# A change to a kernel

A Trainium2 kernel in Tile. Each change is traced through the code before it is run; then its result is given, and at the end why.

## The inputs

From the reference program:

~~~python
D_MODEL = 1024
BATCH = 1
SEQ = 512
DEPTH = 1
HEAD_DIM = 64
MIX_WIDTH = D_MODEL
FOX_WIDTH = MIX_WIDTH // 2
SB_WIDTH = MIX_WIDTH - FOX_WIDTH
N_FOX_HEADS = FOX_WIDTH // HEAD_DIM
N_SB_HEADS = SB_WIDTH // HEAD_DIM
IN_PROJ_WIDTH = 3 * FOX_WIDTH + 3 * SB_WIDTH + N_FOX_HEADS
Q_BLOCK = 128
N_MEM = 256
N_XATTN_HEADS = 4
XATTN_HEAD_DIM = D_MODEL // N_XATTN_HEADS
N_GROUPS = 4
EXPERTS_PER_GROUP = 4
N_EXPERTS = N_GROUPS * EXPERTS_PER_GROUP
TOP_K_IN_GROUP = 2
D_FF_EXPERT = D_MODEL // 4
EPS = 1e-6
kernel_name = "hymba_fox_stickbreak_hmoe_layer"
_drawn_inputs = setup_inputs
def setup_inputs(seed: int = 0) -> dict:
    key = jax.random.key(seed)
    ks = jax.random.split(key, 24)
    f32 = jnp.float32
    nrm = lambda k, shape, scale: jax.random.normal(k, shape, f32) * scale
    gain = lambda k, shape: 1.0 + 0.02 * jax.random.normal(k, shape, f32)
    L = DEPTH
    return {
        "x": jax.random.normal(ks[0], (BATCH, SEQ, D_MODEL), f32),
        "mem": jax.random.normal(ks[1], (BATCH, N_MEM, D_MODEL), f32),
        "norm_mix": gain(ks[2], (L, D_MODEL)),
        "w_in": nrm(ks[3], (L, D_MODEL, IN_PROJ_WIDTH), D_MODEL ** -0.5),
        "b_forget": 3.0 + 0.5 * jax.random.normal(ks[4], (L, N_FOX_HEADS), f32),
        "norm_fox_out": gain(ks[5], (L, FOX_WIDTH)),
        "norm_sb_out": gain(ks[6], (L, SB_WIDTH)),
        "w_out": nrm(ks[7], (L, MIX_WIDTH, D_MODEL), MIX_WIDTH ** -0.5),
        "norm_xattn": gain(ks[8], (L, D_MODEL)),
        "norm_mem": gain(ks[9], (L, D_MODEL)),
        "w_xq": nrm(ks[10], (L, D_MODEL, D_MODEL), D_MODEL ** -0.5),
        "w_xkv": nrm(ks[11], (L, D_MODEL, 2 * D_MODEL), D_MODEL ** -0.5),
        "w_xo": nrm(ks[12], (L, D_MODEL, D_MODEL), D_MODEL ** -0.5),
        "norm_ffn": gain(ks[13], (L, D_MODEL)),
        "w_router_group": nrm(ks[14], (L, D_MODEL, N_GROUPS), D_MODEL ** -0.5),
        "b_router_group": nrm(ks[15], (L, N_GROUPS), 0.01),
        "w_router_expert": nrm(ks[16], (L, D_MODEL, N_EXPERTS), D_MODEL ** -0.5),
        "b_router_expert": nrm(ks[17], (L, N_EXPERTS), 0.01),
        "w_exp_gate": nrm(ks[18], (L, N_EXPERTS, D_MODEL, D_FF_EXPERT), D_MODEL ** -0.5),
        "w_exp_up": nrm(ks[19], (L, N_EXPERTS, D_MODEL, D_FF_EXPERT), D_MODEL ** -0.5),
        "w_exp_down": nrm(ks[20], (L, N_EXPERTS, D_FF_EXPERT, D_MODEL), D_FF_EXPERT ** -0.5),
        "norm_final": gain(ks[21], (D_MODEL,)),
    }
def setup_inputs(seed=0):
    import zlib
    import numpy as np
    out = dict(_drawn_inputs(seed))
    spreads = {}
    factors = {'norm_fox_out': 3.122,
     'norm_sb_out': 3.081,
     'norm_xattn': 8.0,
     'norm_mem': 8.0,
     'norm_ffn': 2.87,
     'b_router_group': 64.0,
     'b_router_expert': 6.866,
     'norm_final': 7.56}
    for name, (base, spread) in spreads.items():
        noise = np.random.default_rng([zlib.crc32(name.encode()), seed]).standard_normal(out[name].shape)
        drawn = base * np.exp(spread * noise) if base else spread * noise
        out[name] = __import__('jax').numpy.asarray(drawn.astype(out[name].dtype))
    for name, factor in factors.items():
        out[name] = (out[name] * factor).astype(out[name].dtype)
    return out
~~~

## The kernel

This version passes the check below. Parts that the changes do not touch are left out, as marked.

~~~python
import itertools
from contextlib import ExitStack
import numpy as np
import concourse.bass as bass
import concourse.tile as tile
from concourse import mybir
from concourse.bass import ds
from concourse.masks import make_identity
F32 = mybir.dt.float32
F32R = mybir.dt.float32r
BF = mybir.dt.bfloat16
I32 = mybir.dt.int32
AF = mybir.ActivationFunctionType
OP = mybir.AluOpType
AX = mybir.AxisListType
PSUM = bass.MemoryType.PSUM
DRAM = bass.MemoryType.DRAM
S = 512
D = 1024
NT = 4
KT = 8
M = 256
HD = 64
NH = 8
XH = 4
NE = 16
FF = 256
CAP = 128
EPS = 1e-6
NEG = -1e30
LATE = NE - 2
def layer(ctx, tc, a, out, dbg=None):
# ... lines 33 to 41 left out
    def pool(c, name, bufs=1, space=None, side=None):
        kw = dict(name=name, bufs=bufs, reuse_waits="tile")
        if space is not None:
            kw["space"] = space
        if side is not None:
            kw["side"] = side
        return c.enter_context(tc.tile_pool(**kw))
# ... lines 49 to 53 left out
    W = {}
    def ring(**kinds):
        for kind, ps in kinds.items():
            W[kind] = itertools.cycle([(p, n) for p, n in ps for _ in range(n)])
    def wtile(kind, shape, dt):
        p, n = next(W[kind])
        return p.tile([128] + shape, dt, name=kind, bufs=n)
    def wload(src, shape):
        raw = wtile("w", shape, F32)
        o = 0
        for s in src:
            n = s.shape[-1]
            nc.sync.dma_start(raw[:, :, o:o + n], s)
            o += n
        return raw
    def wsplit(raw, shape):
        h = wtile("wh", shape, F32R)
        l = wtile("wl", shape, F32R)
        nc.scalar.copy(h, raw)
        nc.vector.tensor_sub(l, raw, h)
        return h, l
    def wget(src, shape):
        return wsplit(wload([src], shape), shape)
    def kmaj(w, cols):
        return w[:, cols].rearrange("(k p) c -> p k c", p=128)
    def rstd_of(ss, width):
        v = small.tile([128, 1], F32, name="rv")
        y = small.tile([128, 1], F32, name="ry")
        t = small.tile([128, 1], F32, name="rt")
        r = small.tile([128, 1], F32, name="rr")
        nc.scalar.activation(y, ss, AF.Ln, bias=eps, scale=1.0 / width)
        nc.scalar.activation(y, y, AF.Exp, scale=-0.5)
        nc.vector.tensor_scalar(v, ss, -0.5 / width, -0.5 * EPS, op0=OP.mult, op1=OP.add)
        nc.vector.scalar_tensor_tensor(t, y, y, v, op0=OP.mult, op1=OP.mult)
        nc.vector.scalar_tensor_tensor(r, t, 1.5, y, op0=OP.add, op1=OP.mult)
        return r
    def rms(wk, src, gain, dst, width):
        junk = wk.tile([128, D], BF, name="junk", bufs=1)
        ss = small.tile([128, 1], F32, name="ss")
        nc.scalar.activation(junk[:, :width], src, AF.Square, accum_out=ss)
        r = rstd_of(ss, width)
        nc.vector.scalar_tensor_tensor(dst, src, r, gain, op0=OP.mult, op1=OP.mult)
    def gain_bc(p, vec, width, bufs):
        g = p.tile([128, width], F32, name="gain", bufs=bufs)
        nc.gpsimd.dma_start(g, vec.partition_broadcast(128))
        return g
    def to_fm(ps, src, dh, dl, off, nk=8, k0=0):
        for half in range(nk // 4):
            pt = next(ps) if hasattr(ps, "__next__") else ps.tile([128, 4, 128], F32, name="tr")
            for j in range(4):
                k = half * 4 + j
                nc.tensor.transpose(pt[:, j, :], src[:, k * 128:(k + 1) * 128], ident)
            sl = (slice(None), slice(k0 + half * 4, k0 + half * 4 + 4), slice(off, off + 128))
            last = (nc.scalar.copy(dh[sl], pt), nc.vector.tensor_sub(dl[sl], pt, dh[sl]))
        return last
    def mm3(o, lhs, rhs, start, stop):
        (lh, ll), (rh, rl) = lhs, rhs
        nc.tensor.matmul(o, lh, rh, start=start, stop=False)
        nc.tensor.matmul(o, lh, rl, start=False, stop=False)
        nc.tensor.matmul(o, ll, rh, start=False, stop=stop)
    nc.scalar.preload_act_table_set("natural_log_exp_and_others")
    ident = consts.tile([128, 128], F32, name="ident")
    make_identity(nc, ident)
    eps = consts.tile([128, 1], F32, name="eps")
    nc.vector.memset(eps, EPS)
    identb = consts.tile([128, 128], BF, name="identb")
    nc.vector.tensor_copy(identb, ident)
    def affine(t, pattern, op, fill, base, cm):
        nc.gpsimd.affine_select(out=t, in_=t, pattern=pattern, compare_op=op,
                                fill=fill, base=base, channel_multiplier=cm)
    mark("ph1const")
    HO = hop.tile([128, NT, D], F32, name="HO")
# ... lines 126 to 130 left out
    negc = pc.tile([128, 128], BF, name="negc")
    nc.gpsimd.memset(negc, 0.0)
    affine(negc, [[1, 128]], OP.is_ge, NEG, 0, -1)
    negs = pc.tile([128, 128], BF, name="negs")
    nc.gpsimd.memset(negs, 0.0)
    affine(negs, [[1, 128]], OP.is_gt, NEG, 0, -1)
    tuneg = pc.tile([128, 512], F32, name="tuneg")
    nc.gpsimd.memset(tuneg, -1.0)
    affine(tuneg[:, 384:], [[-1, 128]], OP.is_ge, 0.0, 0, 1)
    one2 = pc.tile([2, S], F32, name="one2")
    nc.gpsimd.memset(one2, 1.0)
    vp = pool(c1, "vp", side="right")
    V = vp.tile([128, NT, D], F32, name="V")
    ps1 = ExitStack()
    pj = pool(ps1, "pj", bufs=2, space=PSUM)
    trp = pool(ps1, "trp", bufs=1, space=PSUM)
    zp = pool(ps1, "zp", bufs=1, space=PSUM)
    lgp = pool(ps1, "lgp", bufs=1, space=PSUM)
# ... lines 149 to 151 left out
    mh = mp.tile([128, KT, M], F32R, name="mh")
    ml = mp.tile([128, KT, M], F32R, name="ml")
    cu = ExitStack()
    up = pool(cu, "up", side="left")
    uh = up.tile([128, KT, S], F32R, name="uh")
    ul = up.tile([128, KT, S], F32R, name="ul")
    def three():
        while True:
            for p, n in ((trp, "tr"), (lgp, "lg"), (op_, "o4")):
                yield p.tile([128, 4, 128], F32, name=n)
    mark("norm")
    crow = pc.tile([64, S], F32R, name="crow")
    def forget(ff):
        fe = nw.tile([128, NT, 8], F32, name="fe", bufs=1)
# ... lines 166 to 168 left out
        lf = nw.tile([128, NT, 64], F32, name="lf", bufs=1)
# ... lines 170 to 172 left out
        cps = zp.tile([64, S], F32, name="Z", bufs=3)
# ... lines 174 to 176 left out
        ctmp = nw.tile([64, S], F32R, name="ctmp", bufs=1)
# ... lines 178 to 180 left out
    def v_load(g, c, only=None):
        lo = g * 1536 + 1024 + c * 256
        extra = g == 0 and c == 0
        raws = []
        for kh in (range(2) if only is None else (only,)):
            rows = w_in[kh * 512:(kh + 1) * 512, :].rearrange("(k p) c -> p k c", p=128)
            srcs = [rows[:, :, lo:lo + 256]] + ([rows[:, :, 3072:3080]] if extra else [])
            raws.append(wload(srcs, [4, 264 if extra else 256]))
        return raws
    def v_split(raws):
        return [wsplit(raw, list(raw.shape[1:])) for raw in raws]
    def v_tile(g, c, ws, t, ff=None):
        n = 264 if ff else 256
        tl = slice(t * 128, (t + 1) * 128)
        vps = pj.tile([128, n], F32, name="pj")
        for k in range(KT):
            h, l = ws[k // 4]
            mm3(vps, (uh[:, k, tl], ul[:, k, tl]), (h[:, k % 4, :], l[:, k % 4, :]),
                k == 0, k == KT - 1)
        nc.scalar.copy(V[:, t, g * 512 + c * 256:g * 512 + c * 256 + 256], vps[:, 0:256])
        if ff:
            nc.vector.tensor_add(ff[0][:, t, :], vps[:, 256:264], ff[1])
    def v_proj(g, c):
        extra = g == 0 and c == 0
        raws = v_load(g, c)
        with ExitStack() as after:
            for r in (done if extra else ()):
                after.enter_context(tc.issue_after(r.ins))
            ws = v_split(raws)
        if extra:
            bf = nw.tile([128, 8], F32, name="bf", bufs=1)
            nc.gpsimd.dma_start(bf, a["b_forget"][0].partition_broadcast(128))
            ff = nw.tile([128, NT, 8], F32, name="ff", bufs=1)
        for t in range(NT):
            v_tile(g, c, ws, t, (ff, bf) if extra else None)
        if extra:
            forget(ff)
    def qk_proj(g, p):
        res = []
        for which in range(2):
            lo = g * 1536 + which * 512 + p * 128
            h, l = wget(kmaj(w_in, slice(lo, lo + 128)), [KT, 128])
            ps = pj.tile([128, S], F32, name="pj")
            for k in range(KT):
                mm3(ps, (h[:, k, :], l[:, k, :]), (uh[:, k, :], ul[:, k, :]), k == 0, k == KT - 1)
            th = qk.tile([128, S], F32R, name="th", bufs=2)
            tl = qk.tile([128, S], F32R, name="tl", bufs=2)
            if which == 0:
                nc.scalar.activation(th, ps, AF.Copy, scale=0.125)
                nc.vector.scalar_tensor_tensor(tl, ps, 0.125, th, op0=OP.mult, op1=OP.subtract)
            else:
                nc.scalar.copy(th, ps)
                nc.vector.tensor_sub(tl, ps, th)
# ... lines 234 to 236 left out
        for hh in range(2):
            P = slice(hh * 64, hh * 64 + 64)
            QQ = qk.tile([128, S], F32R, name="QQ", bufs=6)
            KH = qk.tile([128, S], F32R, name="KH", bufs=6)
            parts = [(QQ, 0, qh[P, :]), (QQ, 64, ql[P, :]), (KH, 0, kh[P, :]), (KH, 64, kh[P, :])]
            if g:
                KL = qk.tile([128, S], F32R, name="KL", bufs=3)
                parts += [(KL, 0, kl[P, :]), (KL, 64, kl[P, :])]
                heads.append(((QQ, QQ), (KH, KL)))
            else:
                h = 2 * p + hh
                QX = qk.tile([66, S], F32R, name="QX", bufs=3)
                KX = qk.tile([66, S], F32R, name="KX", bufs=3)
# ... lines 250 to 252 left out
            for dst, o, src in parts:
                n = src.shape[0]
                src = src if src.dtype == F32 else src.bitcast(F32)
                nc.sync.dma_start(dst[o:o + n, :].bitcast(F32), src)
        return heads
    def av(o, i, pT, vcol):
        for s in range(i, NT):
            nc.tensor.matmul(o, pT[:, s - i, :], V[:, s, vcol:vcol + HD], start=s == i, stop=s == NT - 1)
    def transposed(p, w, copy):
        pt = trp.tile([128, NT, 128], F32, name="tr")
        for s in range(w // 128):
            nc.tensor.transpose(pt[:, s, :], p[:, s * 128:(s + 1) * 128], ident)
        pT = wk.tile([128, NT, 128], F32, name="pT", bufs=3)
        copy(pT[:, :w // 128, :], pt[:, :w // 128, :])
        return pT
    def fox_head(h, ops):
        Q, K = ops
        for i in range(NT):
# ... lines 271 to 273 left out
            lg = lgp.tile([128, S], F32, name="lg")
# ... lines 275 to 277 left out
            nm = small.tile([128, 1], F32, name="nm")
            nc.vector.reduce_max(nm, lg[:, :w], axis=AX.X, negate=True)
            p = wk.tile([128, S], F32, name="p", bufs=2)
            sm = small.tile([128, 1], F32, name="sm")
            nc.scalar.activation(p[:, :w], lg[:, :w], AF.Exp, bias=nm, scale=1.0, accum_out=sm)
            rs = small.tile([128, 1], F32, name="rs")
            nc.vector.reciprocal(rs, sm)
            pT = transposed(p, w, nc.vector.tensor_copy)
            o4 = op_.tile([128, HD], F32, name="o4")
            av(o4, i, pT, h * HD)
            nc.scalar.activation(HO[:, i, h * HD:(h + 1) * HD], o4, AF.Copy, scale=rs)
    def exp(o, src):
        nc.scalar.activation(o, src, AF.Exp)
    def sb_head(h, ops):
        Q, K = ops
        o4 = op_.tile([128, NT, HD], F32, name="o4")
        for blocks in ((0,), (1, 3), (2,)):
            z = zp.tile([128, 512], F32, name="Z", bufs=3)
# ... lines 296 to 305 left out
            e = wk.tile([128, 512], F32, name="sa", bufs=6)
# ... lines 307 to 310 left out
            c = wk.tile([128, 512], F32, name="sa", bufs=6)
# ... lines 312 to 325 left out
    g_mix = nw.tile([128, D], F32, name="gain", bufs=2)
# ... lines 327 to 332 left out
    for t in range(NT):
        if t:
            rms(nw, xts[t], g_mix, xts[t], D)
        else:
            junk = nw.tile([128, D], BF, name="junk", bufs=1)
            sh = small.tile([128, 2], F32, name="ssf")
            ss = small.tile([128, 1], F32, name="ss")
# ... lines 340 to 360 left out
    g_mem = nw.tile([128, D], F32, name="gain", bufs=2)
    nc.sync.dma_start(g_mem, a["norm_mem"][0].partition_broadcast(128))
    for t in range(2):
        xt = nw.tile([128, D], F32, name="mt", bufs=2)
# ... lines 365 to 389 left out
    kh_ = kmp.tile([128, KT, M], F32R, name="kmh")
    kl_ = kmp.tile([128, KT, M], F32R, name="kml")
    vm = kmp.tile([128, 2, D], F32, name="vm")
    for j2 in range(4):
        kps = pj.tile([128, 2, M], F32, name="pj")
# ... lines 395 to 403 left out
    def xv_weights(c):
        lo = D + c * 256
        return [wget(w_xkv[kh * 512:(kh + 1) * 512, lo:lo + 256].rearrange("(k p) c -> p k c", p=128), [4, 256])
                for kh in range(2)]
    def xv_proj(c, ws, ps, nm):
        vps = ps.tile([128, 2, 256], F32, name=nm)
        for t in range(2):
            tl = slice(t * 128, (t + 1) * 128)
            for k in range(KT):
                h, l = ws[k // 4]
                mm3(vps[:, t, :], (mh[:, k, tl], ml[:, k, tl]),
                    (h[:, k % 4, :], l[:, k % 4, :]), k == 0, k == KT - 1)
        nc.scalar.copy(vm[:, :, c * 256:(c + 1) * 256], vps)
# ... lines 417 to 422 left out
    pj = pool(ps2, "pj2", bufs=2, space=PSUM)
    trp = pool(ps2, "trp2", bufs=2, space=PSUM)
    lgp = pool(ps2, "lgp2", bufs=2, space=PSUM)
    wp2 = pool(cw, "wp2", side="right")
# ... lines 427 to 431 left out
    def fm_pair(p):
        return (p.tile([128, KT, S], F32R, name="fmh", bufs=1),
                p.tile([128, KT, S], F32R, name="fml", bufs=1))
    def token_major_proj(lhs, w, finish, then, ahead=None):
        lh, ll = lhs
        def unit(nh, kc):
            cs = slice(nh * 512, nh * 512 + 512)
            return wget(w[kc * 256:(kc + 1) * 256, cs].rearrange("(k p) c -> p k c", p=128), [2, 512])
        def mms(ps, t, kc, hl):
            h, l = hl
            tl = slice(t * 128, (t + 1) * 128)
            for kk in range(2):
                k = kc * 2 + kk
                mm3(ps, (lh[:, k, tl], ll[:, k, tl]), (h[:, kk, :], l[:, kk, :]), k == 0, k == KT - 1)
        pss = [pj.tile([128, 512], F32, name="pj" + "ab"[t % 2]) for t in range(NT)]
# ... lines 447 to 455 left out
        for t in range(NT):
            ps = pj.tile([128, 512], F32, name="pja")
# ... lines 458 to 463 left out
    g_mx = nw.tile([128, D], F32, name="gain", bufs=1)
    nc.gpsimd.dma_start(g_mx[:, 0:512], a["norm_fox_out"][0].partition_broadcast(128))
    nc.gpsimd.dma_start(g_mx[:, 512:1024], a["norm_sb_out"][0].partition_broadcast(128))
    for t in range(NT):
        u = fma.tile([128, D], F32, name="u", bufs=2)
        rms(nw, HO[:, t, 0:512], g_mx[:, 0:512], u[:, 0:512], 512)
        rms(nw, HO[:, t, 512:1024], g_mx[:, 512:1024], u[:, 512:1024], 512)
        to_fm(trp, u, mx[0], mx[1], t * 128)
    xv_proj(1, ws, lgp, "lg")
    def add_x(t, cs, ps):
        xr = fma.tile([128, 512], F32, name="xr", bufs=2)
        nc.sync.dma_start(xr, x2[t * 128:(t + 1) * 128, cs])
        nc.vector.tensor_add(HO[:, t, cs], ps, xr)
    ux = fm_pair(fmb)
    g_xa = gain_bc(nw, a["norm_xattn"][0], D, 1)
    def norm_xattn(t):
        u = fma.tile([128, D], F32, name="u", bufs=2)
        rms(nw, HO[:, t, :], g_xa, u, D)
        to_fm(trp, u, ux[0], ux[1], t * 128)
    mark("outproj")
    token_major_proj(mx, w_out, add_x, norm_xattn)
# ... lines 485 to 490 left out
    def look(h2, t):
        tl = slice(t * 128, (t + 1) * 128)
        lg = lgp.tile([128, 2, M], F32, name="lg")
# ... lines 494 to 498 left out
        nm = small.tile([128, 2], F32, name="nm2")
        nc.vector.reduce_max(nm, lg, axis=AX.X, negate=True)
        p = fma.tile([128, 2, M], F32, name="xp", bufs=2)
        sm = small.tile([128, 2], F32, name="sm2")
# ... lines 503 to 505 left out
        rs = small.tile([128, 2], F32, name="rs2")
# ... lines 507 to 509 left out
    def gathered(h2, t, p):
        tl = slice(t * 128, (t + 1) * 128)
        pt = trp.tile([128, 2, 2, 128], F32, name="tr")
# ... lines 513 to 515 left out
        pT = fma.tile([128, 2, 2, 128], F32, name="xpT", bufs=2)
        nc.vector.tensor_copy(pT, pt)
        ops = trp.tile([128, 4, 128], F32, name="tr")
# ... lines 519 to 529 left out
    for j in range(KT):
# ... lines 531 to 533 left out
        ps = pj.tile([128, S], F32, name="pj" + "ab"[j % 2])
# ... lines 535 to 549 left out
    NPRE = NEP + 3
    def esplit(raw, n):
        return wsplit(raw, [2, 512] if n % 6 < 4 else [1, D])
    def eslot(n, shape, dt):
        r = n % (NPRE + NEP2)
        p, bufs = (ep, NEP) if r < NEP else (wp, 3) if r < NPRE else (ep2[0], NEP2)
        return p.tile([128] + shape, dt, name="w", bufs=bufs)
    spare = iter(range(6 * NE, 12 * NE))
    def etile(shape, dt=F32):
        return eslot(next(spare), shape, dt)
    def eunit(n):
        e, u = divmod(n, 6)
        if u < 4:
# ... lines 563 to 565 left out
            shape = [2, 512]
        else:
            src = [a["w_exp_down"][0, e][(u - 4) * 128:(u - 3) * 128, :].unsqueeze(1)]
            shape = [1, D]
# ... lines 570 to 577 left out
    T = dram.tile([S, D], F32, name="T")
    Y = dram.tile([LATE * CAP + 1, D], F32, name="Y")
    G = dram.tile([S, NE], F32, name="G")
    zero8 = rt.tile([128, 8], F32, name="zero8")
    nc.gpsimd.memset(zero8, 0.0)
    nc.gpsimd.dma_start(Y[LATE * CAP:, :].rearrange("o (p c) -> (o p) c", p=128), zero8)
    grow = nw.tile([KT, 128], F32, name="gain", bufs=1)
    nc.gpsimd.dma_start(grow, a["norm_ffn"][0].rearrange("(k p) -> k p", p=128))
    gps = lgp.tile([128, KT], F32, name="lg")
    nc.tensor.transpose(gps, grow, ident[0:KT, 0:KT])
    gT = rp.tile([128, KT], F32, name="gT")
    nc.vector.tensor_copy(gT, gps)
    wr = rt.tile([128, KT, 20], F32, name="wr")
# ... lines 591 to 593 left out
    wra = rt.tile([128, KT, 64], F32R, name="wra")
    wrb = rt.tile([128, KT, 64], F32R, name="wrb")
# ... lines 596 to 601 left out
    both = rt.tile([64, 20], F32, name="both")
# ... lines 603 to 605 left out
    br = rt.tile([128, 20], F32, name="br")
    nc.gpsimd.dma_start(br[:, 0:4], a["b_router_group"][0].partition_broadcast(128))
    nc.gpsimd.dma_start(br[:, 4:20], a["b_router_expert"][0].partition_broadcast(128))
    R = rp.tile([128, NT, 20], F32, name="R")
    def rtile(shape, name, dt=F32):
        return rp.tile([128] + shape, dt, name=name)
    before = rt.tile([128, 4, 2, 4], F32, name="before")
# ... lines 613 to 615 left out
    picks = rt.tile([128, 5, 4], F32, name="picks")
# ... lines 617 to 621 left out
    iop = rp.tile([128, CAP], BF, name="iop")
    nc.gpsimd.iota(iop, pattern=[[1, CAP]], base=1, channel_multiplier=0,
                   allow_small_or_imprecise_dtypes=True)
    tokc = rp.tile([128, NT, 2], BF, name="tokc")
# ... lines 626 to 636 left out
    A = rtile([NT, NE], "A", BF)
    posm = rtile([NT, NE], "posm")
    rps = lgp.tile([64, NT, 128], F32, name="lg")
    def router_half(t, half):
        cs = slice(half * 512, half * 512 + 512)
        th = rt.tile([128, 4, 128], F32R, name="tfh", bufs=2)
        tl = rt.tile([128, 4, 128], F32R, name="tfl", bufs=2)
        to_fm(trp, HO[:, t, cs], th, tl, 0, nk=4)
        junk = nw.tile([128, D], BF, name="junk", bufs=1)
        nc.scalar.activation(junk[:, 0:512], HO[:, t, cs], AF.Square, accum_out=ss2[:, t, half:half + 1])
# ... lines 647 to 652 left out
    pps = lgp.tile([128, NT + 1, NE], F32, name="lg")
    pick = rt.tile([128, NT, CAP], F32, name="pick")
    def small_tile(w, name):
        return small.tile([128, w], F32, name=name)
    def route(t):
        rT = rt.tile([64, 128], F32, name="rT", bufs=2)
        W["rT"] = nc.scalar.copy(rT, rps[:, t, :])
        ss = small_tile(1, "ss")
        nc.vector.tensor_add(ss, ss2[:, t, 0:1], ss2[:, t, 1:2])
        r = rstd_of(ss, D)
        pt = trp.tile([128, 20], F32, name="tr")
        nc.tensor.matmul(pt, rT, both, start=True, stop=True)
        nc.vector.scalar_tensor_tensor(R[:, t, :], pt, r, br, op0=OP.mult, op1=OP.add)
        x = R[:, t, :].rearrange("p (s j) -> p s j", s=5)
        xi = x.unsqueeze(3).to_broadcast([128, 5, 4, 4])
        xj = x.unsqueeze(2).to_broadcast([128, 5, 4, 4])
        beat = rt.tile([128, 5, 4, 2, 4], F32, name="beat", bufs=2)
# ... lines 670 to 675 left out
        q = rt.tile([128, 5, 4], F32, name="q", bufs=2)
# ... lines 677 to 685 left out
        u = rt.tile([128, D], F32, name="un", bufs=1)
        nc.vector.scalar_tensor_tensor(u, HO[:, t, :], r, g_ff, op0=OP.mult, op1=OP.mult)
        nc.sync.dma_start(T[t * 128:(t + 1) * 128, :], u)
        W["pick"] = nc.vector.tensor_scalar(pick[:, t, :], iop, posm[:, t, 0:1], r, op0=OP.is_equal, op1=OP.mult)
    def picked(t):
        for k in range(KT):
            nc.tensor.matmul(xs[k // 4][:, k % 4, :], HO[:, t, k * 128:(k + 1) * 128], pick[:, t, :],
                             start=t == 0 and k % 4 == 0, stop=t == NT - 1, skip_group_check=True)
    def add_h(t, cs, ps):
        nc.vector.tensor_add(HO[:, t, cs], ps, HO[:, t, cs])
        router_half(t, cs.start // 512)
    pre = []
    def ahead():
        pre.extend(eunit(n) for n in range(NEP))
# ... lines 700 to 702 left out
    xs = [pj.tile([128, 4, 128], F32, name="pjb") for _ in range(2)]
# ... lines 704 to 708 left out
    cnt = rp.tile([128, NE], F32, name="cnt")
    nc.vector.tensor_copy(cnt, pps[:, NT, :])
    def token_lists(psp, nm, lo, hi):
        cols = range(lo, hi)
        ips = psp.tile([128, len(cols), 5], F32, name=nm)
        for n, c in enumerate(cols):
            oh = rp.tile([128, NT, CAP], BF, name="oh", bufs=2)
            for t in range(NT):
                nc.vector.tensor_scalar(oh[:, t, :], iop, posm[:, t, c:c + 1], None, op0=OP.is_equal)
                rhs = tokc[:, t, :] if c < LATE else tokw[:, t, c - LATE, :]
                nc.tensor.matmul(ips[:, n, 0:rhs.shape[-1]], oh[:, t, :], rhs, start=t == 0,
                                 stop=t == NT - 1)
        s = rp.tile([128, len(cols)], F32, name="lists", bufs=2)
        nc.vector.reduce_sum(s, ips[:, :, 0:2], axis=AX.X)
        done = nc.vector.tensor_copy(idx[:, lo:hi], s)
        if lo >= LATE:
            n = slice(lo - LATE, lo - LATE + 1)
            nc.vector.tensor_scalar(lidx[:, n], s, 1.0, None, op0=OP.add)
            nc.vector.reduce_sum(lw[:, n], ips[:, :, 2:5], axis=AX.X)
        return done
    tokw = rp.tile([128, NT, NE - LATE, 5], BF, name="tokw")
    lidx = rp.tile([128, NE - LATE], F32, name="lidx")
    lw = rp.tile([128, NE - LATE], F32, name="lw")
    idx = rp.tile([128, NE], I32, name="idx")
    cnti = rp.tile([128, NE + 1], I32, name="cnti")
    slots, places = [], []
    w1 = rp.tile([128, NT], F32, name="w1")
    w2 = rp.tile([128, NT], F32, name="w2")
    oh1 = rtile([NT, NE], "oh1")
    oh2 = rtile([NT, NE], "oh2")
    def gate_weights():
        gm = rtile([NT], "gm")
        nc.vector.reduce_max(gm, R[:, :, 0:4], axis=AX.X)
        nc.vector.scalar_tensor_tensor(oh1, rank[:, :, 1:5, :].rearrange("p t g e -> p t (g e)"), 0.0, A,
                                       op0=OP.is_equal, op1=OP.mult)
        ge = rtile([NT, 4], "ge")
        nc.vector.tensor_sub(ge, R[:, :, 0:4], gm.unsqueeze(2).to_broadcast([128, NT, 4]))
        nc.scalar.activation(ge, ge, AF.Exp)
        gs = rtile([NT], "gs")
        nc.vector.reduce_sum(gs, ge, axis=AX.X)
        gv = rtile([NT], "gv")
        nc.vector.reciprocal(gv, gs)
        nc.vector.tensor_sub(oh2, A, oh1)
        dm = rtile([NT], "dm")
        dl = rtile([NT, NE], "dl")
        nc.vector.tensor_sub(dl, oh2, oh1)
        nc.vector.tensor_mul(dl, dl, R[:, :, 4:20])
        nc.vector.reduce_sum(dm, dl, axis=AX.X)
        nc.scalar.activation(dm, dm, AF.Exp)
        dn = rtile([NT], "dn")
        nc.vector.tensor_scalar(dn, dm, 1.0, None, op0=OP.add)
        nc.vector.reciprocal(dn, dn)
        nc.vector.tensor_mul(w1, gv, dn)
        nc.vector.tensor_mul(w2, w1, dm)
        gate = [rtile([NT, NE], f"gate{n}") for n in range(2)]
        for x, oh, w in ((gate[0], oh1, w1), (gate[1], oh2, w2)):
            nc.vector.tensor_mul(x, oh, w.unsqueeze(2).to_broadcast([128, NT, NE]))
        nc.vector.tensor_add(gate[0], gate[0], gate[1])
        nc.sync.dma_start(G.rearrange("(t p) e -> p t e", p=128), gate[0])
        for n in range(NE - LATE):
            nc.vector.tensor_copy(tokw[:, :, n, 0:2], tokc)
        lt = gate[0][:, :, LATE:]
        for n in range(2, 5):
            nc.vector.tensor_copy(tokw[:, :, :, n], lt)
            if n < 4:
                nc.vector.tensor_sub(gate[1][:, :, LATE:], lt, tokw[:, :, :, n])
                lt = gate[1][:, :, LATE:]
    def slot_numbers():
        for n, oh in enumerate((oh1, oh2)):
            sl = rtile([NT, NE], "sl")
            pv = rtile([NT], f"pv{n}")
            ev = rtile([NT], f"ev{n}")
            nc.vector.tensor_mul(sl, posm, oh)
            nc.vector.reduce_sum(pv, sl, axis=AX.X)
            nc.vector.tensor_scalar(pv, pv, -1.0, None, op0=OP.add)
            nc.vector.tensor_mul(sl, oh, ebase.unsqueeze(1).to_broadcast([128, NT, NE]))
            nc.vector.reduce_sum(ev, sl, axis=AX.X)
            ok = rtile([NT], f"ok{n}")
            nc.vector.tensor_scalar(ok, pv, float(CAP), None, op0=OP.is_lt)
            nc.vector.scalar_tensor_tensor(ok, ev, float(LATE * CAP), ok, op0=OP.is_lt, op1=OP.mult)
            sf = rtile([NT], f"sf{n}")
            nc.vector.tensor_add(sf, pv, ev)
            nc.vector.scalar_tensor_tensor(sf, sf, float(-LATE * CAP), ok, op0=OP.add, op1=OP.mult)
            nc.vector.tensor_scalar(sf, sf, float(LATE * CAP), None, op0=OP.add)
            si = rp.tile([128, NT], I32, name=f"slot{n}")
            nc.vector.tensor_copy(si, sf)
            slots.append(si)
            places.append((pv, ev))
        cmax = rp.tile([128, 1], F32, name="cmax")
        nc.vector.reduce_max(cmax, cnt, axis=AX.X)
        nc.vector.tensor_copy(cnti[:, 0:NE], cnt)
        nc.vector.tensor_copy(cnti[:, NE:NE + 1], cmax)
    mark("lists")
    token_lists(lgp, "lg", 0, 1)
    c2.close()
    c3 = ExitStack()
    ep2[0] = pool(c3, "ep2", side="right")
    xp = pool(c3, "xp", side="right")
    def xtiles():
        return [xp.tile([128, KT, 128], F32R, name=n, bufs=2) for n in ("xh", "xl")]
    x = xtiles()
    xf = xp.tile([128, KT, 128], F32, name="y", bufs=2)
    for half in range(2):
        ks = slice(half * 4, half * 4 + 4)
        nc.vector.tensor_mul(xf[:, ks, :], xs[half], gT[:, ks].unsqueeze(2).to_broadcast([128, 4, 128]))
        nc.scalar.copy(x[0][:, ks, :], xf[:, ks, :])
        W["xl"] = nc.vector.tensor_sub(x[1][:, ks, :], xf[:, ks, :], x[0][:, ks, :])
    ps2.close()
    def overflow():
        Y2 = dram.tile([NE * 3 * CAP, D], F32, name="Y2")
        P2 = dram.tile([NE * 128, NT], F32, name="P2")
        wg = a["w_exp_gate"][0].rearrange("e d f -> (e d) f")
        wu = a["w_exp_up"][0].rearrange("e d f -> (e d) f")
        wd = a["w_exp_down"][0].rearrange("e f d -> (e f) d")
        most = nc.values_load(cnti[0:1, NE:NE + 1], min_val=0, max_val=S)
        with tc.If(most > CAP), ExitStack() as co:
            xo = pool(co, "xo", side="right")
            ps = pool(co, "ops", bufs=2, space=PSUM)
            zero = xo.tile([128, D], F32, name="zero")
            nc.vector.memset(zero, 0.0)
            oslots, ow = [], []
            for n, ((pv, ev), w) in enumerate(zip(places, (w1, w2))):
                wo = xo.tile([128, NT], F32, name=f"wo{n}")
                nc.vector.scalar_tensor_tensor(wo, pv, float(CAP), w, op0=OP.is_ge, op1=OP.mult)
                of = xo.tile([128, NT], F32, name=f"of{n}")
                nc.vector.tensor_scalar(of, pv, -float(CAP), 0.0, op0=OP.add, op1=OP.max)
                nc.vector.scalar_tensor_tensor(of, ev, 3.0, of, op0=OP.mult, op1=OP.add)
                oi = xo.tile([128, NT], I32, name=f"oslot{n}")
                nc.vector.tensor_copy(oi, of)
                oslots.append(oi)
                ow.append(wo)
            for e in range(NE):
                nc.sync.dma_start(P2[e * 128:(e + 1) * 128, :], posm[:, :, e])
            with tc.For_i(0, NE, 1) as e:
                pe = xo.tile([128, NT], F32, name="pe")
                nc.sync.dma_start(pe, P2[ds(e * 128, 128), :])
                for r in range(3):
                    n_e = nc.values_load(cnti[0:1, ds(e, 1)], min_val=0, max_val=S)
                    rows = Y2[ds(e * 3 * CAP + r * CAP, CAP), :]
                    with tc.If(n_e > CAP * (r + 1)) as more:
                        ior = xo.tile([128, CAP], F32, name="ior")
                        nc.vector.tensor_scalar(ior, iop, float(CAP * (r + 1)), None, op0=OP.add)
                        ips = ps.tile([128, 2], F32, name="ips", bufs=1)
                        for t in range(NT):
                            oh = xo.tile([128, CAP], BF, name="ooh", bufs=2)
                            nc.vector.tensor_scalar(oh, ior, pe[:, t:t + 1], None, op0=OP.is_equal)
                            nc.tensor.matmul(ips, oh, tokc[:, t, :], start=t == 0, stop=t == NT - 1)
                        sl = xo.tile([128, 1], F32, name="osl")
                        nc.vector.reduce_sum(sl, ips, axis=AX.X)
                        oidx = xo.tile([128, 1], I32, name="oidx")
                        nc.vector.tensor_copy(oidx, sl)
                        xe = xo.tile([128, D], F32, name="oxe")
                        nc.gpsimd.indirect_dma_start(
                            out=xe, out_offset=None, in_=T[:, :],
                            in_offset=bass.IndirectOffsetOnAxis(ap=oidx[:, :1], axis=0))
                        xT = xo.tile([128, KT, 128], F32, name="oxT")
                        for half in range(2):
                            pt = ps.tile([128, 4, 128], F32, name="opt")
                            for j in range(4):
                                k = half * 4 + j
                                nc.tensor.transpose(pt[:, j, :], xe[:, k * 128:(k + 1) * 128], ident)
                            nc.scalar.copy(xT[:, half * 4:half * 4 + 4, :], pt)
                        gu = ps.tile([128, 2 * FF], F32, name="ogu", bufs=1)
                        for c in range(4):
                            w = xo.tile([128, 2, 2 * FF], F32, name="ow", bufs=1)
                            for o, src in ((0, wg), (FF, wu)):
                                nc.sync.dma_start(w[:, :, o:o + FF],
                                                  src[ds(e * D + c * 256, 256), :].rearrange(
                                                      "(k p) f -> p k f", p=128))
                            for kk in range(2):
                                k = c * 2 + kk
                                nc.tensor.matmul(gu, xT[:, k, :], w[:, kk, :], start=k == 0,
                                                 stop=k == KT - 1)
                        sg = xo.tile([128, FF], F32, name="osg")
                        nc.scalar.activation(sg, gu[:, 0:FF], AF.Silu)
                        nc.vector.tensor_mul(sg, gu[:, FF:2 * FF], sg)
                        pt = ps.tile([128, 4, 128], F32, name="opt")
                        for f in range(2):
                            nc.tensor.transpose(pt[:, f, :], sg[:, f * 128:(f + 1) * 128], ident)
                        hT = xo.tile([128, 2, 128], F32, name="ohT")
                        nc.scalar.copy(hT, pt[:, 0:2, :])
                        wdt = xo.tile([128, 2, D], F32, name="owd")
                        nc.sync.dma_start(wdt, wd[ds(e * FF, FF), :].rearrange(
                            "(f p) d -> p f d", p=128))
                        y = xo.tile([128, D], F32, name="oy")
                        for nh in range(2):
                            cs = slice(nh * 512, nh * 512 + 512)
                            dp = ps.tile([128, 512], F32, name="odn")
                            for f in range(2):
                                nc.tensor.matmul(dp, hT[:, f, :], wdt[:, f, cs], start=f == 0,
                                                 stop=f == 1)
                            nc.scalar.copy(y[:, cs], dp)
                        nc.sync.dma_start(rows, y)
                    with more.Else():
                        nc.sync.dma_start(rows, zero)
            for t in range(NT):
                for n in range(2):
                    g = xo.tile([128, D], F32, name="oxe")
                    nc.gpsimd.indirect_dma_start(
                        out=g, out_offset=None, in_=Y2[:, :],
                        in_offset=bass.IndirectOffsetOnAxis(ap=oslots[n][:, t:t + 1], axis=0))
                    nc.vector.scalar_tensor_tensor(HO[:, t, :], g, ow[n][:, t:t + 1], HO[:, t, :],
                                                   op0=OP.mult, op1=OP.add)
            g_fin = gain_bc(xo, a["norm_final"], D, 1)
            for t in range(NT):
                ot = xo.tile([128, D], F32, name="oxe")
                rms(xo, HO[:, t, :], g_fin, ot, D)
                nc.sync.dma_start(out[t * 128:(t + 1) * 128, :], ot)
    xes = {}
    def gather(e):
        xe = xp.tile([128, D], F32, name="xe", bufs=3)
        nc.gpsimd.indirect_dma_start(out=xe, out_offset=None, in_=T[:, :],
                                     in_offset=bass.IndirectOffsetOnAxis(ap=idx[:, e:e + 1], axis=0))
        xes[e] = xe
    mark("experts")
    ps3 = ExitStack()
    gup = pool(ps3, "gup", bufs=2, space=PSUM)
    trp = pool(ps3, "trp3", bufs=2, space=PSUM)
    dnp = pool(ps3, "dnp", bufs=4, space=PSUM)
    raws, ylate = {}, []
    sws = {}
    def slot_weights(e):
        sw = xp.tile([128, NE], F32, name="sw", bufs=3)
        nc.gpsimd.indirect_dma_start(out=sw, out_offset=None, in_=G[:, :],
                                     in_offset=bass.IndirectOffsetOnAxis(ap=idx[:, e:e + 1], axis=0))
        sws[e] = sw[:, e:e + 1]
    def head(e):
        for n in range(6 * e, 6 * e + 6):
            raws[n] = pre[n] if n < NPRE else eunit(n)
        if e == 0:
            return
        x = xtiles()
        to_fm(trp, xes[e], *x, 0)
        if e + 2 < NE:
            gather(e + 2)
        if e < LATE - 1:
            slot_weights(e + 1)
        return x
    def gate_up(e, x):
        xh, xl = x
        gu = gup.tile([128, 2 * FF], F32, name="gu")
        for c in range(4):
            n = 6 * e + c
            with ExitStack() as after:
                for r in gates.get(n, ()):
                    after.enter_context(tc.issue_after(r.ins))
                h, l = esplit(raws[n], n)
            for kk in range(2):
                k = c * 2 + kk
                mm3(gu, (xh[:, k, :], xl[:, k, :]), (h[:, kk, :], l[:, kk, :]), k == 0, k == KT - 1)
        return gu
    head(0)
    gates = {n: (W["rT"], W["pick" if n < 1 else "xl"]) for n in range(4)}
    token_lists(trp, "tr", 1, 4)
    gather(1)
    gather(2)
    gate_weights()
    slot_weights(0)
    slot_weights(1)
    for e in range(NE):
        xn = head(e + 1) if e + 1 < NE else None
        gu = gate_up(e, x)
        x = xn
        if e + 4 < NE:
            token_lists(trp, "tr", e + 4, e + 5)
        if e == 2:
            slot_numbers()
        sg = xp.tile([128, FF], F32, name="sg", bufs=1)
        silu = nc.scalar.activation(sg, gu[:, 0:FF], AF.Silu)
        hid = xp.tile([128, FF], F32, name="hid", bufs=1)
        nc.vector.tensor_mul(hid, gu[:, FF:2 * FF], sg)
        pt = trp.tile([128, 4, 128], F32, name="tr")
        for f in range(2):
            nc.tensor.transpose(pt[:, f, :], hid[:, f * 128:(f + 1) * 128], ident)
        hh = xp.tile([128, 128], F32R, name="hh", bufs=2)
        hl = xp.tile([128, 128], F32R, name="hl", bufs=2)
        hf = xp.tile([128, 128], F32, name="hf", bufs=2)
        nc.scalar.copy(hh, pt[:, 0, :])
        nc.vector.tensor_copy(hf, pt[:, 1, :])
        nc.vector.tensor_sub(hl, pt[:, 0, :], hh)
        n = 6 * e + 4
        dh, dl = esplit(raws[n], n)
        late = e >= LATE
        if late:
            y = [etile([2, 512], F32R) for _ in range(2)]
            ylate.append(y)
        else:
            y = xp.tile([128, D], F32, name="y", bufs=2)
        for nh in range(2):
            cs = slice(nh * 512, nh * 512 + 512)
            dp = dnp.tile([128, 512], F32, name="dn")
            mm3(dp, (hh, hl), (dh[:, 0, cs], dl[:, 0, cs]), True, False)
            nc.tensor.matmul(dp, hf, raws[n + 1][:, 0, cs], start=False, stop=True)
            if late:
                w = lw[:, e - LATE:e - LATE + 1]
                nc.scalar.activation(y[0][:, nh, :], dp, AF.Copy, scale=w)
                nc.vector.scalar_tensor_tensor(y[1][:, nh, :], dp, w, y[0][:, nh, :],
                                               op0=OP.mult, op1=OP.subtract)
            else:
                nc.scalar.activation(y[:, cs], dp, AF.Copy, scale=sws[e])
        if not late:
            nc.sync.dma_start(Y[e * CAP:(e + 1) * CAP, :], y)
        if e == LATE:
            for n in range(2):
                for t in range(NT):
                    nc.gpsimd.indirect_dma_start(
                        out=HO[:, t, :], out_offset=None, in_=Y[:, :],
                        in_offset=bass.IndirectOffsetOnAxis(ap=slots[n][:, t:t + 1], axis=0),
                        compute_op=OP.add)
    with tc.issue_after(silu.ins):
        nc.scalar.preload_act_table_set("natural_log_exp_and_others")
    mark("combine")
    g_fin = etile([D])
    nc.gpsimd.dma_start(g_fin, a["norm_final"].partition_broadcast(128))
    P = etile([NE - LATE, NT, 128], F32R)
    for n in range(NE - LATE):
        for t in range(NT):
            nc.vector.tensor_scalar(P[:, n, t, :], iop, float(t * 128), lidx[:, n:n + 1],
                                    op0=OP.add, op1=OP.is_equal)
    junk = etile([2, 512], F32)
    for t in range(NT):
        ss = small.tile([128, 2], F32, name="ssf")
        for nh in range(2):
            cs = slice(nh * 512, nh * 512 + 512)
            cp = dnp.tile([128, 512], F32, name="dn")
            for n in range(NE - LATE):
                for part in range(2):
                    nc.tensor.matmul(cp, P[:, n, t, :], ylate[n][part][:, nh, :],
                                     start=n == 0 and part == 0, stop=n == 1 and part == 1)
            nc.vector.tensor_add(HO[:, t, cs], cp, HO[:, t, cs])
            nc.scalar.activation(junk[:, nh, :], HO[:, t, cs], AF.Square, accum_out=ss[:, nh:nh + 1])
        st = small.tile([128, 1], F32, name="ss")
        nc.vector.tensor_add(st, ss[:, 0:1], ss[:, 1:2])
        r = rstd_of(st, D)
        ot = etile([2, 512])
        for nh in range(2):
            cs = slice(nh * 512, nh * 512 + 512)
            nc.vector.scalar_tensor_tensor(ot[:, nh, :], HO[:, t, cs], r, g_fin[:, cs],
                                           op0=OP.mult, op1=OP.mult)
            nc.sync.dma_start(out[t * 128:(t + 1) * 128, cs], ot[:, nh, :])
    c3.close()
    cw.close()
    ps3.close()
    overflow()
_INS = ["x", "mem", "norm_mix", "w_in", "b_forget", "norm_fox_out", "norm_sb_out", "w_out",
        "norm_xattn", "norm_mem", "w_xq", "w_xkv", "w_xo", "norm_ffn", "w_router_group",
        "b_router_group", "w_router_expert", "b_router_expert", "w_exp_gate", "w_exp_up",
        "w_exp_down", "norm_final"]
def kernel(**inputs):
    import concourse.bacc as _bacc
    from concourse.bass_utils import run_bass_kernel_spmd as _run
    nc = _bacc.Bacc("TRN2", target_bir_lowering=False, num_devices=1)
    arrays, aps = {}, {}
    for name in _INS:
        arr = np.ascontiguousarray(inputs[name][:, ::-1] if name == "x" else inputs[name])
        arrays[f"in_{name}_dram"] = arr
        aps[name] = nc.dram_tensor(f"in_{name}_dram", arr.shape, mybir.dt.from_np(arr.dtype),
                                   kind="ExternalInput").ap()
    o = nc.dram_tensor("out_0_dram", (1, S, D), F32, kind="ExternalOutput").ap()
    with tile.TileContext(nc) as tc, ExitStack() as ctx:
        layer(ctx, tc, aps, o[0])
    r = _run(nc, [arrays], core_ids=[0])
    return np.ascontiguousarray(r.results[0]["out_0_dram"][:, ::-1])
~~~

## The check

Each version is built for the chip and then run in the instruction-level simulator with its race detector on. The run must end, and the outputs must be finite and agree with the reference within bounds. A version can fail by a data race, a semaphore race, a deadlock, NaN or inf, wrong values, a read of memory that it has not written, or a refusal by the build. The simulator fills memory that was never written with NaN and refuses most reads of bytes that still belong to an earlier tile. Tile gives a tile its slot at its first write; tiles of one tag take their slots in the order in which the code first writes them, while other ready work may be reordered; a deadlock over slots is found when the kernel is built.

## Change 1, to the kernel above

~~~diff
--- before.py
+++ after.py
@@ -958,10 +958,9 @@
                 mm3(gu, (xh[:, k, :], xl[:, k, :]), (h[:, kk, :], l[:, kk, :]), k == 0, k == KT - 1)
         return gu
     head(0)
-    gates = {n: (W["rT"], W["pick" if n < 1 else "xl"]) for n in range(4)}
-    token_lists(trp, "tr", 1, 4)
+    gates = {n: (W["rT"], W["pick" if n < 4 else "xl"]) for n in range(4)}
+    token_lists(trp, "tr", 1, 2)
     gather(1)
-    gather(2)
     gate_weights()
     slot_weights(0)
     slot_weights(1)
@@ -969,6 +968,9 @@
         xn = head(e + 1) if e + 1 < NE else None
         gu = gate_up(e, x)
         x = xn
+        if e == 0:
+            token_lists(trp, "tr", 2, 4)
+            gather(2)
         if e + 4 < NE:
             token_lists(trp, "tr", e + 4, e + 5)
         if e == 2:
~~~

### Trace

1. The diff, hunk by hunk.
 - `gates`: the test `n < 1` becomes `n < 4`, so units 1 to 3 follow `W["pick"]` instead of `W["xl"]`. This touches only order edges on the splits of expert 0.
 - `token_lists(trp, "tr", 1, 4)` becomes `(1, 2)`. It touches PSUM tag `tr`, tags `oh` and `lists`, and columns of `idx`.
 - `gather(2)` leaves the prologue. It touches tag `xe` (3 bufs) and `idx[:, 2:3]`.
 - Inside the loop, at `e == 0` and after `gate_up`, come `token_lists(trp, "tr", 2, 4)` and `gather(2)`.

2. Gates. `W["pick"]` is set in `route` by `nc.vector.tensor_scalar(pick[:, t, :], ...)`, and `W["rT"]` by `nc.scalar.copy(rT, ...)`. Parts of `route` are left out, but both assignments are printed. Does an edge to an earlier Vector instruction create a cycle? `pick` is traced ahead of the `xl` subtraction and depends on `posm`, `iop` and `r`, none of which come from an expert split. Data waits of the splits on `raws[n]` are separate from these edges. The change only lets `esplit` for units 1 to 3 go earlier, so no circular wait arises here.

3. Shapes of the list calls. For (1, 2): `ips` is [128, 1, 5], one column, four accumulating matmuls over t, and `s` is [128, 1]. For (2, 4): `ips` is [128, 2, 5] and `s` is [128, 2]. Each column's group closes at t = 3 before the next begins in the bank, and the sum reads columns 0:2, both written since `tokc[:, t, :]` has width 2. Neither range reaches LATE = 14, so `lidx` and `lw` stay untouched. Nothing is wrong with the operands.

4. Who writes `idx`, and when? The only printed writer is `done = nc.vector.tensor_copy(idx[:, lo:hi], s)`. In program order:
 - `token_lists(lgp, "lg", 0, 1)` writes column 0.
 - `token_lists(trp, "tr", 1, 2)` writes column 1.
 - `gather(1)` reads column 1, which is written.
 - `slot_weights(0)` and `slot_weights(1)` read columns 0 and 1, both written.
 The prologue is sound.

5. First loop trip, e = 0. The first line is `xn = head(e + 1)`, so `head(1)` runs. It takes `xes[1]`, which exists. Then `if e + 2 < NE: gather(e + 2)` gives `gather(3)`, reading `idx[:, 3:4]` as row offsets into `T`. Has column 3 been written? Before the change, `(1, 4)` covered columns 1, 2 and 3 ahead of this. Now columns 2 and 3 come from `token_lists(trp, "tr", 2, 4)`, which is traced after `head(1)` and after `gate_up(0, x)`. Next, `if e < LATE - 1: slot_weights(e + 1)` gives `slot_weights(2)`, reading `idx[:, 2:3]`, equally unwritten.

6. Could reordering rescue these reads? Dependencies follow traced order: a write traced after a read is a write-after-read, so the later copy into `idx[:, 2:4]` waits for the gathers and cannot go ahead of them. `idx` is allocated once as `rp.tile([128, NE], I32, name="idx")`; the printed lines contain no memset of it. The offset bytes of column 3 are therefore fill or an older tile's bytes on every schedule. As int32, a NaN pattern is a number outside the 512 rows of `T`, so even a permitted read would address out of bounds.

7. Is the key `xes[2]` present in time? `gather(2)` runs at the end of trip 0, and `head(2)` on trip 1 reads `xes[2]`. There is no missing key. Tag `xe` is now first written in order 1, 3, 2, then 4 in `head(2)`. The fourth tile takes the slot of `xes[1]`, which `to_fm` in `head(1)` has finished reading by traced order. No slot cycle appears.

8. Middle and last trips. At e = 1, `head(2)` gathers 4, whose column comes from `token_lists(trp, "tr", 4, 5)` on trip 0. At e = 7, `head(8)` gathers 10, column 10 having come from trip 6. At e = 13, `head(14)` gathers 15, from trip 11. These have their writer first; the shortfall is confined to trip 0.

9. Weighing. The gate change and the reordered `xe` ring hold up. The certain fault, on any schedule, is that `gather(3)` and `slot_weights(2)` in `head(1)` use columns 3 and 2 of `idx` before any instruction fills them. The expected first failure is a read of unwritten memory, or an out-of-bounds row index from it, ahead of any wrong or NaN output.

Verdict before the run: it reads memory that it has not written, or goes out of bounds (chance of passing: 2 in 100).

### Result

The version read memory that it had not written, or went out of bounds.

~~~text
RuntimeError: Attempt to read data for sbuf tensor idx_5201 (id: 835) accessed memory that's uninitialized
~~~

## Trying a fix

Step 5 found this: the uninitialized tensor `idx_5201` is `idx`, whose columns 3 and 2 `head(1)` reads through `gather(3)` and `slot_weights(2)`. Those two calls must follow `token_lists(trp, "tr", 2, 4)`; moving them there keeps the lists deferred.

~~~diff
--- before.py
+++ after.py
@@ -940,7 +940,7 @@
         x = xtiles()
         to_fm(trp, xes[e], *x, 0)
-        if e + 2 < NE:
+        if 1 < e < NE - 2:
             gather(e + 2)
-        if e < LATE - 1:
+        if 1 < e < LATE - 1:
             slot_weights(e + 1)
         return x
@@ -972,4 +972,6 @@
             token_lists(trp, "tr", 2, 4)
             gather(2)
+            gather(3)
+            slot_weights(2)
         if e + 4 < NE:
             token_lists(trp, "tr", e + 4, e + 5)
~~~

Every column of `idx` now has its writer ahead of its reader. Tag `xe` is first written for experts 1, 2, 3, 4, and tag `sw` for 0, 1, 2, 3, so each fourth tile takes a slot whose last use is in trip 0. No tile is added. The remaining risk is the earlier gate edge on units 1 to 3, or a slot wait through left-out pools that the first fault hid; neither shows a cycle in the printed lines. Chance of passing: 90 in 100.

The patched version passed the check.

The run confirms that, once `gather(3)` and `slot_weights(2)` follow `token_lists(trp, "tr", 2, 4)`, this version passes; it was not run on a chip. The patch cures the fault and undoes no line of the change. It gives up the early issue of those two calls from `head(1)`, which the deferred lists require anyway. The gate edges and the moved lists passed together.

## Why change 1 failed

The deciding rule comes from the check: a gather's read of index bytes that no instruction has written is refused. A write traced later than such a read must wait for it, so no schedule can supply the bytes in time. In the first kernel `head(1)` was protected by `token_lists(trp, "tr", 1, 4)` ahead of the loop.

A chip would be harmed too, by the code itself: expert 3's rows of `T` and expert 2's rows of `G` would be picked by leftover bytes, and nothing gathers them again. This was not run.

The trace in hindsight. Step 5 decided it, with step 6 showing that reordering cannot help. Step 8 has one false line: "At e = 13, `head(14)` gathers 15". There `e + 2` is 16, which fails `e + 2 < NE`; column 15 is gathered by `head(13)`, called on trip 12, and its writer on trip 11 still comes first, so the finding stands. Step 7 says that `gather(2)` runs at the end of trip 0; the code places it right after `gate_up(0, x)`, with most of the trip still to come, which changes nothing in that step's conclusion. Step 6's out-of-bounds row number rests on the NaN fill read as int32, which the run did not test; the message reports uninitialized bytes only.

The patched version keeps the new `gates` line and passed, in line with step 2. It does not test step 7's `xe` order of 1, 3, 2, because there `gather(3)` follows `gather(2)`.

To carry over. When the filling of an index tile is split and part of it moves into a software-pipelined loop, list the columns that each trip's look-ahead calls read, beginning with the first trip (here `e + 2` and `e + 1` inside `head(1)`), and check that each one's writer stands earlier in the code.
